# A change to a kernel

A Trainium2 kernel in raw Bass. Each change is traced through the code before it is run; then its result is given, and at the end why.

## The inputs

From the reference program:

~~~python
D_MODEL = 1024
BATCH = 1
SEQ = 512
DEPTH = 1
HEAD_DIM = 64
FOX_HEADS = 8
SB_HEADS = 4
POOL_GROUPS = 4
POOL_WINDOWS = (2, 4, 8, 16)
POOL_GROUP_DIM = 64
FOX_W = FOX_HEADS * HEAD_DIM
SB_W = SB_HEADS * HEAD_DIM
POOL_W = POOL_GROUPS * POOL_GROUP_DIM
D_MIX = FOX_W + POOL_W + SB_W
Q_BLOCK = 128
EPS = 1e-6
NEG = -1e30
IN_SPLITS = (
    FOX_W, FOX_W, FOX_W, FOX_W,
    FOX_HEADS,
    POOL_W, POOL_W,
    SB_W, SB_W, SB_W, SB_W,
)
D_IN = sum(IN_SPLITS)
DEPTH_2 = 2
N_A_LAYERS = DEPTH_2 // 2
N_B_LAYERS = DEPTH_2 - N_A_LAYERS
M_HEADS = 4
M_DV = D_MODEL // M_HEADS
M_DK = M_DV // 2
M_CHUNK = 64
GATE_CAP = 15.0
M_QK_W = M_HEADS * M_DK
M_V_W = M_HEADS * M_DV
M_IN_COLS = 2 * M_QK_W + 2 * M_V_W + 2 * M_HEADS
M_SPLITS = [M_QK_W, 2 * M_QK_W, 2 * M_QK_W + M_V_W, 2 * M_QK_W + 2 * M_V_W, 2 * M_QK_W + 2 * M_V_W + M_HEADS]
A_HEAD_DIM = 64
A_Q_HEADS = D_MODEL // A_HEAD_DIM
A_KV_HEADS = 4
A_GROUP = A_Q_HEADS // A_KV_HEADS
WINDOW = 128
PLE_DIM = 256
def setup_inputs(seed=0):
    out = dict(first_inputs(seed))
    for name, value in second_inputs(seed + 1).items():
        if name != "x":
            out[name + "_2"] = value
    return out
def setup_inputs(seed=0):
    import zlib
    import numpy as np
    out = dict(_drawn_inputs(seed))
    spreads = {}
    factors = {'norm_g': 4.388,
     'q_norm_g': 31.036,
     'k_norm_g': 26.308,
     'pool_scale': 22.882,
     'a_b_igate_2': 200.0,
     'a_head_norm_g_2': 200.0,
     'kv_b_2': 8.0,
     'b_b_q_2': 47.857,
     'b_sinks_2': 8.0,
     'b_b_o_2': 4.247,
     'ple_b_gate_2': 8.0,
     'a_b_fgate_2': 8.0}
    for name, (base, spread) in spreads.items():
        noise = np.random.default_rng([zlib.crc32(name.encode()), seed]).standard_normal(out[name].shape)
        drawn = base * np.exp(spread * noise) if base else spread * noise
        out[name] = __import__('jax').numpy.asarray(drawn.astype(out[name].dtype))
    for name, factor in factors.items():
        out[name] = (out[name] * factor).astype(out[name].dtype)
    return out
~~~

## The kernel

This version passes the check below. Parts that the changes do not touch are left out, as marked.

~~~python
from contextlib import ExitStack
import numpy as np
import concourse.bass as bass
from concourse import mybir
F32 = mybir.dt.float32
F32R = mybir.dt.float32r
I32 = mybir.dt.int32
BF16 = mybir.dt.bfloat16
ACT = mybir.ActivationFunctionType
ALU = mybir.AluOpType
P = 128
T = 512
NT = T // P
D = 1024
KD = D // P
D_FF = 4 * D
HALF_FF = D_FF // 2 // P
HD = 64
FOX_HEADS, SB_HEADS, POOL_GROUPS = 8, 4, 4
M_HEADS, M_DK, M_DV = 4, 128, 256
Q_HEADS = 16
POOL_WINDOWS = (2, 4, 8, 16)
PAD = POOL_WINDOWS[-1]
ROPE_DIM, ROPE_THETA = 16, 500000.0
ROPE_APART = 32
# ... lines 26 to 29 left out
RAW_SLOTS, W_SLOTS = 2, 4
# ... lines 31 to 50 left out
        self.first, self.tiles, self.per_tile, self.reader = first, tiles, per_tile, reader
        self.blocks = int(tiles * per_tile)
        self.last = first + self.blocks
        self.act_before, self.dve_before = act_before, dve_before
        self.before = act_before if reader == "act" else dve_before
# ... lines 56 to 68 left out
PLAN, N_BLOCKS = plan()
def constant_columns():
    r, c = np.arange(P)[:, None], np.arange(P)[None, :]
    half = ROPE_DIM // 2
# ... lines 73 to 95 left out
    at, cols = {}, []
    for name, a in parts.items():
        a = np.asarray(a, np.float32)
        at[name] = (sum(x.shape[1] for x in cols), a.shape[1])
# ... lines 100 to 111 left out
Q_ORDER = [(2 * g + half) * 4 + j for g in range(2) for j in range(4) for half in range(2)]
# ... lines 113 to 128 left out
def build(nc, x, weights, constants, params, positions, ple_in, out):
    with ExitStack() as ctx:
        def sb(name, shape, dt=F32, where=None):
            if where is None:
                return ctx.enter_context(nc.sbuf_tensor(name, shape, dt, side="right"))
            return where.enter_context(nc.sbuf_tensor(name, shape, dt, side="left"))
        def sem(name):
            return ctx.enter_context(nc.semaphore(name))
        X = sb("X", [P, KD, T])
        A_hi = sb("A_hi", [P, KD, T], F32R, ctx)
# ... lines 139 to 145 left out
        SQ = sb("SQ", [P, 2, T])
        MEAN = sb("MEAN", [P, T])
        COS, SIN = sb("COS", [P, T]), sb("SIN", [P, T])
        MIX = sb("MIX", [P, 2, T])
        SMALL = sb("SMALL", [P, 64])
# ... lines 151 to 158 left out
        with ExitStack() as part:
# ... lines 160 to 165 left out
            with ExitStack() as sub:
                R_hi, R_lo = sb("R_hi", [P, KD, T], F32R, sub), sb("R_lo", [P, KD, T], F32R, sub)
                RSTD = sb("RSTD", [P, T], F32, sub)
            G1 = sb("G1", [P, 8, T], F32, part)
            WIN, POOLED = sb("WIN", [P, 2, PAD + T], F32, part), MIX
            with ExitStack() as sub:
                NEG_C = sb("NEG_C", [P, FOX_HEADS, T], BF16, sub)
# ... lines 173 to 180 stand in the diff
            with ExitStack() as sub:
                SP_lo = sb("SP_lo", [P, 2, PACKED], F32R, sub)
                SP_hi = sb("SP_hi", [P, 2, PACKED], F32R, sub)
            with ExitStack() as sub:
                ANG, TURN = sb("ANG", [P, T], F32, sub), sb("TURN", [P, T], F32, sub)
                ROT_TMP = sb("ROT_TMP", [P, T], F32, sub)
        with ExitStack() as part:
# ... lines 188 to 193 left out
            DEC = sb("DEC", [P, M_HEADS, PACKED], F32, part)
            STATS = sb("STATS", [P, M_HEADS, NT, 6], F32, part)
            AGGR = sb("AGGR", [P, M_HEADS, NT, 2], F32, part)
            with ExitStack() as sub:
                MG = sb("MG", [36, 3, T], F32, sub)
                ROWS = sb("ROWS", [M_HEADS, 4, T], F32, sub)
                REST = sb("REST", [36, T], F32, sub)
                PARTS_B = sb("PARTS_B", [68, T], BF16, sub)
                SELECT_B = sb("SELECT_B", [68, M_HEADS * P], BF16, sub)
        with ExitStack() as part:
            QK3 = sb("QK3", [P, 10, T], F32, part)
            V3 = sb("V3", [P, NT, 2, P], F32, part)
# ... lines 206 to 212 stand in the diff
            H_lo = sb("H_lo", [P, HALF_FF, T], F32R, part)
            RELU = sb("RELU", [P, 2, T], F32, part)
            SQR = sb("SQR", [P, 2, T], F32, part)
# ... lines 216 to 220 left out
        PS = ctx.enter_context(nc.psum_tensor("PS", [P, 8, T], F32))
        def const(name, width=None, row=slice(None), skip=0):
            at, full = CONST_AT[name]
            return CONST[row, at + skip:at + skip + (width or full)]
# ... lines 225 to 231 left out
        w_in = [sem(f"w_in{s}") for s in range(RAW_SLOTS)]
# ... lines 233 to 236 left out
        by_act, by_dve = sums_read["act"], sums_read["dve"]
        a_hi, a_lo = sem("a_hi"), sem("a_lo")
# ... lines 239 to 247 left out
        turned = sem("turned")
# ... lines 249 to 254 left out
        mix_ready = sem("mix_ready")
# ... lines 256 to 264 left out
        sb_scored, sb_soft, sb_sp1, sb_sp_hi, sb_sp_lo, sb_summed, sb_att, sb_weighed = (
            sem("sb_" + n) for n in ("scored", "soft", "sp1", "sp_hi", "sp_lo", "summed", "att", "weighed"))
        m_tanh, m_capped, m_soft, m_log_f, m_shifted, m_rows, m_cols_turned, m_cols = (
            sem("m_" + n) for n in ("tanh", "capped", "soft", "log_f", "shifted", "rows", "cols_turned", "cols"))
        m_spread, m_dec, m_scored, m_w, m_weighed, m_var, m_sd, m_normed, m_turned = (
            sem("m_" + n) for n in ("spread", "dec", "scored", "w", "weighed", "var", "sd", "normed", "turned"))
# ... lines 271 to 276 left out
        class Attention:
            def __init__(self, name, pairs, per_pair, keys, column):
# ... lines 279 to 281 left out
                self.maxed = sem(name + "_maxed")
                self.sink_in = sem(name + "_sink_in")
                self.sinked = sem(name + "_sinked")
                self.exped = sem(name + "_exped")
                self.turned = sem(name + "_turned")
                self.read_by_act = sem(name + "_read_by_act")
# ... lines 288 to 296 stand in the diff
        def fox_keys(i):
            return 0, (i + 1) * P
# ... lines 299 to 307 stand in the diff
        def fox_width(g):
            return sum(width for at, i, width in fox_blocks(g))
        FOX = Attention("fox", 4, 3, fox_keys, lambda i, h: 2 * i + h)
# ... lines 311 to 320 stand in the diff
            at = PARAM_AT["sinks"][0] + 2 * p
            return PARAM[:, at:at + 2]
        def packed_scores(h, j=None, skip=0):
            banks = PS[:, 3:6, :] if h % 2 == 0 else PS[:, 0:3, :]
            flat = banks.rearrange("p b t -> p (b t)")
            return flat[:, 0:PACKED] if j is None else flat[:, PACKED_AT[j] + skip:PACKED_AT[j] + T - j * P]
# ... lines 327 to 342 left out
        def mixed1(k):
            return QK[:, k, :] if not isinstance(k, int) or k < 4 else G1[:, k, :]
# ... lines 345 to 365 left out
        A_STAGE = {n: i for i, n in enumerate(["norm", "mixed1", "x1", "mixed2", "ln0", "ln1", "ple0", "mixed3",
# ... lines 367 to 369 left out
        def _(sp):
# ... lines 371 to 378 left out
            def fetch(n, s):
                if early(n, RAW_SLOTS):
                    return
                sp.wait_ge(w_lo, n - RAW_SLOTS + 1)
                sp.dma_start(W_raw[:, s, :], weights[n]).then_inc(w_in[s], 16)
            grouped(sp, N_BLOCKS, fetch, RAW_SLOTS)
            for i in range(KD - 1):
                sp.wait_ge(by_dve, PLAN["gate1"].before + i + 1)
# ... lines 387 to 389 left out
            sp.wait_ge(by_dve, PLAN["gate1"].before + KD)
# ... lines 391 to 393 left out
        def _(pool):
            def split(n, s, use):
                r = s % RAW_SLOTS
                pool.wait_ge(w_in[r], 16 * (use + 1))
                if not early(n, W_SLOTS):
                    pool.wait_ge(block_done, n - W_SLOTS + 1)
                pool.tensor_tensor(HOLD[:, 1 + s:2 + s], HOLD[:, 0:1], HOLD[:, 0:1], ALU.add)
                pool.tensor_scalar(W_hi[:, s, :], W_raw[:, r, :], 1.0, 1.0, ALU.mult, ALU.mult).then_inc(w_hi, 1)
# ... lines 402 to 417 stand in the diff
                        between=None, by_halves=False, apart=False, order=range(KD)):
                ph = PLAN[phase]
# ... lines 420 to 424 left out
                def low_products(k):
                    if k == 0 and apart:
                        pe.wait_ge(x1_lo, 1)
                    else:
                        pe.wait_ge(a_lo, ready_at + k + (0 if apart else 1))
# ... lines 430 to 471 left out
                def tile(i, j):
# ... lines 473 to 486 left out
                    for b in range(per):
                        slot = (ph.first + j * per + b) % W_SLOTS
                        pe.wait_ge(w_lo, i * per + (ph.first + b + 1))
                        for count, k in enumerate(order):
# ... lines 491 to 495 left out
                            first, last = at == 0, at == per * KD - 1
# ... lines 497 to 531 left out
            def window_values(between):
                ph, banks = PLAN["v3"], VALUE_BANKS["v3"]
                def multiply(b, t, k):
# ... lines 535 to 537 left out
                    first, last = k == 0 and t % 2 == 0, k == KD - 1
# ... lines 539 to 626 left out
            def head_norm(i):
# ... lines 628 to 630 left out
                if i >= 2:
                    pe.wait_ge(qk_normed, i - 1)
# ... lines 633 to 652 stand in the diff
                def scores(g):
                    p = g // 3
                    if g >= 2:
                        pe.wait_ge(FOX.exped, 2 * (g - 1))
                    elif g == 1:
                        pe.wait_ge(by_act, PLAN["v1"].before + 2)
# ... lines 659 to 668 left out
                    for at, i, width in fox_blocks(g):
                        for h in range(2):
                            mm = pe.matmul(PS[:, score_bank(g, h), at + width - P:at + width], IDENT_B[:], FOX_MASK_B[:],
                                           start=False, stop=True, skip_group_check=True)
                    mm.then_inc(FOX.scored, 1)
# ... lines 674 to 715 stand in the diff
                    if g == 0:
                        pe.wait_ge(window_set, 1)
                        pe.wait_ge(roped, 3)
                        pe.wait_ge(by_act, PLAN["rope3"].before + 8)
                    elif g == 1:
                        pe.wait_ge(roped, 10)
                    else:
                        pe.wait_ge(SWA.exped, 4 * (g - 1))
# ... lines 724 to 726 left out
                    for i in (2 * c, 2 * c + 1):
                        first, width = swa_keys(i)
                        for h in range(2):
                            half = slice(h * HD, h * HD + HD)
                            mm = pe.matmul(PS[:, score_bank(g, h), window_columns(i)], QK3[half, p + 2, i * P:i * P + P],
                                           QK3[half, p // 4, first:first + width], start=False, stop=True,
                                           skip_group_check=True)
                    mm.then_inc(SWA.scored, 1)
# ... lines 735 to 741 stand in the diff
                        pe.wait_ge(by_dve, PLAN["v3"].before + v + 1)
                    for at in range(0, 2 * SWA.width(v), P):
                        mm = pe.transpose(PS[:, 6 + v % 2, at:at + P], PR3[:, v % 4, at:at + P], const("ident"))
                    mm.then_inc(SWA.turned, 1)
# ... lines 746 to 773 stand in the diff
                pe.matmul(PS[:, 7 - c, :], PARAM[:, at:at + P], POOLED[:, c, :], start=True, stop=True).then_inc(pool_done, 1)
            def late_tile(i, bank, tiles=range(KD)):
                ph = PLAN["late1"]
                slot = (ph.first + i) % W_SLOTS
                pe.wait_ge(w_lo, ph.first + i + 1)
                for k in tiles:
                    w = slice(k * P, k * P + P)
                    pe.matmul(PS[:, bank, :], W_hi[:, slot, w], A_hi[:, k, :], start=k == 0, stop=False)
                    pe.matmul(PS[:, bank, :], W_lo[:, slot, w], A_hi[:, k, :], start=False, stop=False)
                    done = pe.matmul(PS[:, bank, :], W_hi[:, slot, w], A_lo[:, k, :], start=False, stop=k == KD - 1)
                if tiles[-1] == KD - 1:
                    done.then_inc(block_done, 1)
            def turn_late_values(i):
                pe.wait_ge(by_act, PLAN["late1"].before + 1 + i)
                for t in range(NT):
                    mm = pe.transpose(PS[:, 6 + i, t * P:t * P + P], SQ[:, i, t * P:t * P + P], const("ident"))
                mm.then_inc(turned, 1)
            def stick_breaking():
                def scores(c):
                    if c == 0:
                        pe.wait_ge(mix_ready, KD + FOX_HEADS // 2)
# ... lines 795 to 806 left out
                def sums(h):
                    def add(part, j):
# ... lines 809 to 823 left out
                def weigh(c):
                    pe.wait_ge(sb_att_later, 2 * c + 2)
                    for j in (1, 2, 3, 0):
                        if j == 0:
                            pe.wait_ge(sb_att, 2 * c + 2)
                        for h in (2 * c, 2 * c + 1):
                            half = slice(h % 2 * HD, h % 2 * HD + HD)
                            mm = pe.matmul(PS[half, 6 + c, j * P:T], V1[:, j, 4 + c, half], packed(ATT, h % 2, j),
                                           start=j == 1, stop=j == 0, skip_group_check=True)
                    mm.then_inc(sb_weighed, 1)
# ... lines 834 to 878 left out
            def matrix_memory():
                def scores(h):
                    if h >= 2:
                        pe.wait_ge(m_w, h)
                    for j in (1, 3, 2, 0):
                        if h == 0 and j == 0:
                            pe.wait_ge(by_act, PLAN["out2"].act_before)
                        mm = pe.matmul(memory_scores(h, j), MQK[:, 2 * h + 1, j * P:j * P + P], MQK[:, 2 * h, j * P:T],
                                       start=j != 3, stop=True, skip_group_check=True)
                    mm.then_inc(m_scored, 1)
                def weigh(h):
                    pe.wait_ge(m_w, h + 1)
                    for i in range(NT):
                        if h == M_HEADS - 1 and i == NT - 1:
                            turn_memory(2)
                        if NT * h + i >= 5:
                            pe.wait_ge(m_normed, NT * h + i - 4)
                        for j in range(i + 1):
                            mm = pe.matmul(memory_out_and_sum(h, i), packed(DEC, h, j, (i - j) * P, P), V2[:, j, h, :],
                                           start=j == 0, stop=j == i)
                        mm.then_inc(m_weighed, 1)
# ... lines 900 to 1001 left out
        def _(act):
# ... lines 1003 to 1010 left out
            def split(source, k, stage, ready, at):
                act.wait_ge(ready, at)
                act.activation(A_hi[:, k, :], source, ACT.Copy).then_inc(a_hi, 1)
# ... lines 1014 to 1079 left out
            def sb_pool(i, bank, at):
                if i < 2:
                    act.activation(SBQ[:, i, :], bank, ACT.Copy, scale=QK_SCALE).then_inc(by_act, 1)
                elif i < 4:
                    act.activation(SBK[:, i - 2, :], bank, ACT.Copy).then_inc(by_act, 1)
                else:
                    act.activation(PX[:, i - 4, PAD:], bank, ACT.Copy).then_inc(by_act, 1)
            def token_values(phase, finished, dst):
                ph = PLAN[phase]
                for t in range(NT):
                    if t < NT - 1:
                        act.wait_ge(finished, t + 1)
                    else:
                        act.wait_ge(block_done, ph.last)
                    groups = dst(t).shape[1]
                    act.activation(dst(t), PS[:, VALUE_BANKS[phase][t], :].rearrange("p (g c) -> p g c", g=groups),
                                   ACT.Copy).then_inc(by_act, 1)
            def into(dst, func, bias=None):
                def step(i, bank, at):
# ... lines 1099 to 1120 stand in the diff
                def copy(g):
                    width = fox_width(g)
                    act.wait_ge(FOX.turned, 2 * g + 1)
# ... lines 1124 to 1142 stand in the diff
                    act.wait_ge(SWA.maxed, v // 2 + 1)
                    if v >= 4:
                        act.wait_ge(SWA.turned, v - 3)
                    act.activation(PR3[:, v % 4, h * width:h * width + width], PS[:, score_bank(v // 2, h), window_columns(i)],
                                   ACT.Exp, bias=SMALL[:, at:at + 1],
                                   accum_out=sum_columns(p)[:, at:at + 1]).then_inc(SWA.exped, 1)
                def copy(v):
                    width = 2 * SWA.width(v)
                    act.wait_ge(SWA.turned, v + 1)
# ... lines 1152 to 1176 stand in the diff
                    later = slice(PACKED_AT[1], PACKED)
                    act.wait_ge(sb_summed, 2 * h + 1)
                    act.activation(ATT[:, h % 2, later], packed_scores(h)[:, later], ACT.Exp).then_inc(sb_att_later, 1)
                    act.wait_ge(sb_summed, 2 * h + 2)
                    act.activation(packed(ATT, h % 2, 0), packed_scores(h, 0), ACT.Exp).then_inc(sb_att, 1)
# ... lines 1182 to 1194 left out
                def softplus_hi(h):
                    act.wait_ge(sb_sp1, h + 1)
                    act.activation(packed(SP_hi, h % 2), packed(ATT, h % 2), ACT.Copy).then_inc(sb_sp_hi, 1)
# ... lines 1198 to 1227 left out
                split(mixed1(6), 6, 1, mix_ready, KD + 5)
                late_silu(4, 4)
                for k, count in ((7, 6), (4, 7), (5, 8)):
                    split(mixed1(k), k, 1, mix_ready, KD + count)
            def late_value(i):
# ... lines 1233 to 1239 stand in the diff
                act.wait_ge(by_act, PLAN["qk2"].act_before + 1)
                act.activation(MG[:, 1, :], MG[:, 0, :], ACT.Tanh, scale=1.0 / CAP).then_inc(m_tanh, 1)
                act.wait_ge(m_capped, 1)
# ... lines 1243 to 1245 left out
                act.activation(ROWS[:, 3, :], MG[fg, 1, :], ACT.Copy).then_inc(m_shifted, 1)
            def memory_columns():
# ... lines 1248 to 1250 left out
                act.activation(MCOL[:, :, 1, :], cols[:, :, 1, :], ACT.Exp, scale=-2.0).then_inc(m_cols, 1)
                act.wait_ge(m_cols, 1)
            def decays(heads):
                for h in heads:
                    act.wait_ge(m_spread, h + 1)
                    plain = spread_bank(h)
                    for j in range(NT):
# ... lines 1258 to 1260 left out
                        last = act.activation(packed(DEC, h, j, 0, P), PS[:, plain + 1, j * P:j * P + P], ACT.Exp, bias=u)
                    last.then_inc(m_dec, 1)
            def matrix_memory():
                load_table(ACT.Sqrt)
                def normed(h, half):
# ... lines 1266 to 1269 left out
                    for i in (2 * half, 2 * half + 1):
                        act.activation(H2F[:, h, i, :], memory_out(h, i), ACT.Identity,
                                       scale=SMALL[:, 12 + 4 * h + i:13 + 4 * h + i],
                                       bias=SMALL[:, 48 + i:49 + i]).then_inc(m_normed, 1)
                def mixed(f):
                    split(MIX[:, f % 2, :], f, 3, mix_ready, 16 + f + 1)
# ... lines 1276 to 1365 left out
            def rope(i, bank, at):
                if i >= 2:
                    act.wait_ge(roped, i - 1)
                for to in range(0, P, ROPE_APART):
                    rows, swapped = slice(to, to + ROPE_APART), slice(to ^ ROPE_APART, (to ^ ROPE_APART) + ROPE_APART)
                    last = act.activation(PS[rows, 4 + i % 2, :], bank[swapped], ACT.Identity,
# ... lines 1372 to 1432 left out
        def _(dve):
            own = Own(dve, dve_own)
            def low_part(k, stage_at, source, count=None):
                dve.wait_ge(a_hi, (k if count is None else count) + (stage_at + 1))
                dve.tensor_tensor(A_lo[:, k, :], source, A_hi[:, k, :].bitcast(F32), ALU.subtract).then_inc(a_lo, 1)
# ... lines 1438 to 1538 left out
            def fox_qk():
                for i in range(2):
                    head_low(i)
                for i in range(8):
                    inverse = PS[:, 4 + i % 2, :]
# ... lines 1544 to 1557 left out
            def window_values(g):
# ... lines 1559 to 1563 left out
                else:
                    dve.wait_ge(block_done, ph.last)
                dve.tensor_tensor(V3[:, 2 * g:2 * g + 2, :, :].rearrange("p t a b -> p t (a b)"),
                                  PS[:, VALUE_BANKS["v3"][g], :].rearrange("p (t c) -> p t c", t=2), bias,
                                  ALU.add).then_inc(by_dve, 1)
            def forgetting_attention():
                def maxima(g):
                    blocks, bank = fox_blocks(g), score_bank(g, 0)
                    raw_at, neg_at = 32 + 4 * (g % 2), FOX.column(blocks[0][1], 0)
                    dve.wait_ge(FOX.scored, g + 1)
                    for n, (at, i, width) in enumerate(blocks):
                        last = dve.tensor_reduce(SMALL[:, raw_at + 2 * n:raw_at + 2 * n + 2],
                                                 PS[:, bank:bank + 2, at:at + width], mybir.AxisListType.X, ALU.max)
                    last.then_inc(FOX.scores_read, 1)
                    dve.wait_ge(FOX.scores_read, g + 1)
                    columns = 2 * len(blocks)
                    dve.tensor_scalar(SMALL[:, neg_at:neg_at + columns], SMALL[:, raw_at:raw_at + columns], -1.0, None,
                                      ALU.mult).then_inc(FOX.maxed, 1)
                def copy(g):
                    width = fox_width(g)
                    dve.wait_ge(FOX.turned, 2 * g + 2)
# ... lines 1585 to 1610 stand in the diff
                dve.memset(WINDOW_B[:, 0:P], NEG)
                dve.tensor_copy(WINDOW_B[:, P:2 * P], CONST[:, at + P:at + 2 * P])
                dve.tensor_copy(WINDOW_B[:, 2 * P:6 * P].rearrange("p (n c) -> p n c", n=2),
# ... lines 1614 to 1620 stand in the diff
                    raw = SMALL[:, at:at + 4].rearrange("p (h s) -> p h s", h=2)
                    bank = score_bank(g, 0)
                    dve.wait_ge(SWA.scored, g + 1)
# ... lines 1624 to 1630 stand in the diff
                    width = 2 * SWA.width(v)
                    dve.wait_ge(SWA.turned, v + 1)
# ... lines 1633 to 1679 stand in the diff
                    own(dve.memset(WIN[:, :, 0:PAD], 0.0))
                src, dst = PX[:, c, :], 0
                steps = POOL_WINDOWS[2 * c + 1].bit_length() - 1
                for s in range(steps):
                    rows = slice(HD, P) if s == steps - 1 else slice(0, P)
# ... lines 1685 to 1689 left out
                wide, narrow = 1 - dst, dst
# ... lines 1691 to 1703 left out
            def stick_breaking():
# ... lines 1705 to 1713 left out
                def low(k):
                    low_part(k, KD, mixed1(k), OUT1_ORDER.index(k))
                def mix(c):
                    dve.wait_ge(sb_weighed, c + 1)
                    dve.tensor_tensor(mixed1(6 + c), PS[:, 6 + c, :], G1[:, 6 + c, :], ALU.mult).then_inc(mix_ready, 1)
# ... lines 1719 to 1782 left out
            def layer_norm(n, stage_at):
                total, square, var = SMALL[:, 44:48], SMALL[:, 52:56], SMALL[:, 56:60]
# ... lines 1785 to 1877 left out
            def matrix_memory():
# ... lines 1879 to 1886 left out
                def statistics(h, half):
                    den, var, blocks = small("r", h, half), small("sd", h, half), slice(2 * half, 2 * half + 2)
# ... lines 1889 to 1901 left out
                def scales(h, half):
                    s, shift, blocks = small("sd", h, half), SMALL[:, 48 + 2 * half:50 + 2 * half], slice(2 * half, 2 * half + 2)
# ... lines 1904 to 1913 left out
                def mix(f):
                    dve.wait_ge(m_turned, f + 1)
                    mix_slot(f, 24)
                    dve.scalar_tensor_tensor(out=MIX[:, f % 2, :], in0=PS[:, TURNED_BANK[f], :], scalar=param("head_g", f),
                                             in1=O2[:, f, :], op0=ALU.mult, op1=ALU.mult).then_inc(mix_ready, 1)
# ... lines 1919 to 1955 left out
                dve.tensor_copy(IDENT_B[:], const("ident"))
# ... lines 1957 to 1960 left out
                dve.tensor_scalar(NEG_SINK[:], PARAM[:, PARAM_AT["sinks"][0]:PARAM_AT["sinks"][0] + Q_HEADS], -1.0, None,
                                  ALU.mult)
# ... lines 1963 to 2004 left out
def lay_out(a):
# ... lines 2006 to 2014 left out
    half, rest = ROPE_DIM // 2, ROPE_DIM + ROPE_APART - ROPE_DIM // 2
# ... lines 2016 to 2027 left out
        half = D_FF // 2
# ... lines 2029 to 2037 left out
    def col(v, at=0):
# ... lines 2039 to 2047 left out
    sinks = np.broadcast_to(a["b_sinks_2"][0][np.array(Q_ORDER)][None, :], (P, Q_HEADS))
# ... lines 2049 to 2084 left out
~~~

## The check

Each version is built for the chip and then run in the instruction-level simulator with its race detector on. The run must end, and the outputs must be finite and agree with the reference within bounds. A version can fail by a data race, a semaphore race, a deadlock, NaN or inf, wrong values, a read of memory that it has not written, or a refusal by the build. The simulator fills memory that was never written with NaN and refuses most reads of bytes that still belong to an earlier tile. The race detector takes semaphore waits and drains, with what follows from them, as order. Queue order serves between TensorE's matmuls and transposes, except in the row-tile case below; on another engine it does not order a compute instruction's write after an earlier compute instruction's read, whatever the distance. It also counts as data races, when nothing orders them, two engines on one PSUM bank and 32-partition quadrant, reads included; two matmuls from different row tiles of one tiling mode into one bank and quadrant; and two Pool instructions in which different Q7 cores both read or both write the same 16 partitions, the cores being counted from each operand's start partition. A wait on an engine's compute instruction covers its earlier compute instructions. Most reads of SBUF or PSUM bytes last written under another tensor's name are refused, padding included.

## Change 1, to the kernel above

~~~diff
--- before.py
+++ after.py
@@ -173,8 +173,7 @@
                 with ExitStack() as prelude:
                     FF = sb("FF", [FOX_HEADS, 3, T], F32, prelude)
                     FF_PART = sb("FF_PART", [FOX_HEADS, 3, T], BF16, prelude)
-                PR, PT = sb("PR", [P, 2, T], F32, sub), sb("PT", [P, 4, T], F32, sub)
-                SHARE, TO_TURN = sb("SHARE", [P, T], F32, sub), sb("TO_TURN", [P, T], F32, sub)
+                PR, PT = sb("PR", [P, 4, T], F32, sub), sb("PT", [P, 4, T], F32, sub)
                 MINUS_R = sb("MINUS_R", [P, 2, P], F32R, sub)
             with ExitStack() as sub:
                 ATT = sb("ATT", [P, 2, PACKED], F32, sub)
@@ -206,7 +205,6 @@
             RAWQ = sb("RAWQ", [P, 2, T], F32, part)
             PR3, PT3 = sb("PR3", [P, 4, T], F32, part), sb("PT3", [P, 4, T], F32, part)
             WINDOW_B = sb("WINDOW_B", [P, 6 * P], BF16, part)
-            SHARE3 = sb("SHARE3", [P, T], F32, part)
             B_hi, B_lo = sb("B_hi", [P, KD, T], F32R, part), sb("B_lo", [P, KD, T], F32R, part)
         with ExitStack() as part:
             H_hi = sb("H_hi", [P, HALF_FF, T], F32R, part)
@@ -288,9 +286,7 @@
                 self.read_by_dve = sem(name + "_read_by_dve")
                 self.weighed = sem(name + "_weighed")
                 self.inverted = sem(name + "_inverted")
-                self.widened = sem(name + "_widened")
-                self.spread = sem(name + "_spread")
-                self.shared = sem(name + "_shared")
+                self.scaled = sem(name + "_scaled")
                 self.steps = per_pair * pairs
             def width(self, v):
                 return self.keys(v % NT)[1]
@@ -299,9 +295,9 @@
         def swa_keys(i):
             return (0, P) if i == 0 else ((i - 1) * P, 2 * P)
         MEAN_AT, RSTD_AT = 48, 60
-        O_BANK, SPREAD_BANK = 1, 0
-        def share_bank(S, p):
-            return 6 if S is SWA and p == SWA.pairs - 1 else SPREAD_BANK
+        LATE_BANK = 0
+        def out_bank(p):
+            return 1 - p % 2
         FOX_GROUPS = [[(0, 0), (P, 1)], [(0, 2)], [(0, 3)]]
         def fox_blocks(g):
             return [(at, i, (i + 1) * P) for at, i in FOX_GROUPS[g % 3]]
@@ -311,10 +307,14 @@
         SWA = Attention("swa", 8, NT, swa_keys, lambda i, h: NT * h + i)
         def window_columns(i):
             return slice(i % 2 * 2 * P + (P if i == 0 else 0), (i % 2 + 1) * 2 * P)
+        def fox_slot(g, h):
+            return 2 * (g % 2) + h
         def score_bank(v, h):
             return 2 + 2 * (v % 2) + h
         def sum_columns(p):
             return SMALL[:, 16 + 8 * (p % 2):24 + 8 * (p % 2)]
+        def of_group(at, g):
+            return SMALL[:, at:at + 2 * NT].rearrange("p (h i) -> p h i", h=2)[:, :, 2 * (g % 2):2 * (g % 2) + 2]
         def sink_pair(p, neg=False):
             if neg:
                 return NEG_SINK[:, 2 * p:2 * p + 2]
@@ -402,16 +402,44 @@
                 pool.wait_ge(w_hi, n + 1)
                 pool.tensor_tensor(W_lo[:, s, :], W_raw[:, r, :], W_hi[:, s, :].bitcast(F32),
                                    ALU.subtract).then_inc(w_lo, 1)
+            def splits(first, last):
+                uses = W_SLOTS // RAW_SLOTS
+                whole, end = -(-first // W_SLOTS), last // W_SLOTS
+                for n in range(first, min(last, whole * W_SLOTS)):
+                    split(n, n % W_SLOTS, n // RAW_SLOTS)
+                if whole < end:
+                    with pool.Fori(whole, end) as g:
+                        for s in range(W_SLOTS):
+                            split(g * W_SLOTS + s, s, g * uses + s // RAW_SLOTS)
+                for n in range(max(first, end * W_SLOTS), last):
+                    split(n, n % W_SLOTS, n // RAW_SLOTS)
+            def scale(rows, column):
+                return pool.tensor_scalar(rows, rows, column, None, ALU.mult)
+            def fox_shares():
+                for g in range(FOX.steps):
+                    pool.wait_ge(FOX.inverted, g + 1)
+                    for h in range(2):
+                        for first, i, width in fox_blocks(g):
+                            at = FOX.column(i, h)
+                            last = scale(PR[:, fox_slot(g, h), first:first + width], sum_columns(g // 3)[:, at:at + 1])
+                        last.then_inc(FOX.scaled, 1)
+            def window_shares():
+                for v in range(SWA.steps):
+                    p, i, width = v // NT, v % NT, SWA.width(v)
+                    if v % 2 == 0:
+                        pool.wait_ge(SWA.inverted, v // 2 + 1)
+                    for h in range(2):
+                        at = SWA.column(i, h)
+                        last = scale(PR3[:, v % 4, h * width:h * width + width], sum_columns(p)[:, at:at + 1])
+                    last.then_inc(SWA.scaled, 1)
             pool.memset(HOLD[:], 0.0).then_inc(hold_set, 1)
             pool.wait_ge(hold_set, 1)
-            uses = W_SLOTS // RAW_SLOTS
-            for n in range(W_SLOTS):
-                split(n, n, n // RAW_SLOTS)
-            with pool.Fori(1, N_BLOCKS // W_SLOTS) as g:
-                for s in range(W_SLOTS):
-                    split(g * W_SLOTS + s, s, g * uses + s // RAW_SLOTS)
-            for n in range(N_BLOCKS // W_SLOTS * W_SLOTS, N_BLOCKS):
-                split(n, n % W_SLOTS, n // RAW_SLOTS)
+            splits(0, W_SLOTS)
+            splits(W_SLOTS, PLAN["late1"].first + 3)
+            fox_shares()
+            splits(PLAN["late1"].first + 3, PLAN["out3"].first + 2)
+            window_shares()
+            splits(PLAN["out3"].first + 2, N_BLOCKS)
         @block.tensor
         def _(pe):
             def product(phase, hi, lo, ready, ready_at, beside=None, woven=False,
@@ -633,20 +661,12 @@
                 bank = PS[:, beside_bank(i), :]
                 pe.matmul(bank, HEAD_MEAN_R[:], SQ_hi[:, i % 2, :], start=True, stop=False)
                 pe.matmul(bank, HEAD_MEAN_R[:], SQ_lo[:, i % 2, :], start=False, stop=True).then_inc(qk_ms, 1)
-            def spread_inverse(S, p):
-                wide = TO_TURN[:] if S is FOX else RAWQ[:, 0, :]
-                pe.wait_ge(S.widened, p + 1)
-                if S is FOX and p == 0:
-                    pe.wait_ge(by_act, PLAN["late1"].before + 1)
-                for i in range(NT):
-                    mm = pe.transpose(PS[:, share_bank(S, p), i * P:i * P + P], wide[:, i * P:i * P + P], const("ident"))
-                mm.then_inc(S.spread, 1)
             def weigh_step(S, p, i, values, moving):
                 keys_from, width = S.keys(i)
                 for j in range(width // P):
                     for h in range(2):
                         half = slice(h * HD, h * HD + HD)
-                        mm = pe.matmul(PS[half, O_BANK, i * P:i * P + P], values(p, keys_from // P + j)[:, half],
+                        mm = pe.matmul(PS[half, out_bank(p), i * P:i * P + P], values(p, keys_from // P + j)[:, half],
                                        moving(h, j * P), start=j == 0, stop=(j + 1) * P == width, skip_group_check=True)
                 return mm
             def forgetting_attention():
@@ -674,42 +694,44 @@
                 def copied(g, h):
                     pe.wait_ge(FOX.read_by_dve if h else FOX.read_by_act, g + 1)
                 def transposes(g, h):
-                    pe.wait_ge(FOX.exped, 2 * g + h + 1)
+                    pe.wait_ge(FOX.scaled, 2 * g + h + 1)
                     if g:
                         copied(g - 1, h)
                     elif h == 0:
                         pe.wait_ge(by_act, PLAN["v1"].before + NT)
                     for at in range(0, fox_width(g), P):
-                        mm = pe.transpose(PS[:, 6 + h, at:at + P], PR[:, h, at:at + P], const("ident"))
+                        mm = pe.transpose(PS[:, 6 + h, at:at + P], PR[:, fox_slot(g, h), at:at + P], const("ident"))
                     mm.then_inc(FOX.turned, 1)
                 def weigh(g):
                     p = g // 3
                     copied(g, 0)
                     copied(g, 1)
-                    if g % 3 == 0 and p:
-                        pe.wait_ge(mix_ready, KD + p)
+                    if g == 3:
+                        pe.wait_ge(by_act, PLAN["late1"].before + 1)
+                    if g % 3 == 0 and p >= 2:
+                        pe.wait_ge(mix_ready, KD + p - 1)
                     for first, i, width in fox_blocks(g):
                         mm = weigh_step(FOX, p, i, lambda p, j: V1[:, j, p, :],
                                         lambda h, at: PT[:, 2 * (g % 2) + h, first + at:first + at + P])
                     mm.then_inc(FOX.weighed, 1)
                 scores(0)
                 scores(1)
-                late_tile(0, SPREAD_BANK)
+                late_tile(0, LATE_BANK)
                 for g in range(FOX.steps):
+                    if g + 2 < FOX.steps:
+                        scores(g + 2)
                     if g == FOX.steps - 1:
-                        pe.wait_ge(FOX.exped, 2 * g)
-                        late_tile(1, 2, range(0, 2))
+                        late_tile(1, 2, range(1, 2))
+                    if g:
+                        weigh(g - 1)
+                    if g == FOX.steps - 2:
+                        pe.wait_ge(FOX.exped, 2 * (g + 1))
+                        late_tile(1, 2, range(0, 1))
                     transposes(g, 0)
                     transposes(g, 1)
-                    if g:
-                        weigh(g - 1)
-                        if g % 3 == 0:
-                            spread_inverse(FOX, g // 3 - 1)
-                    if g + 2 < FOX.steps:
-                        scores(g + 2)
+                late_tile(1, 2, range(2, 4))
                 weigh(FOX.steps - 1)
-                spread_inverse(FOX, FOX.pairs - 1)
-                late_tile(1, 2, range(2, KD))
+                late_tile(1, 2, range(4, KD))
             def window_attention():
                 def scores(g):
                     p, c = g // 2, g % 2
@@ -735,7 +757,7 @@
                 def copied(v):
                     pe.wait_ge(SWA.read_by_dve if v % 2 else SWA.read_by_act, v // 2 + 1)
                 def transposes(v):
-                    pe.wait_ge(SWA.exped, 2 * v + 2)
+                    pe.wait_ge(SWA.scaled, v + 1)
                     if v >= 2:
                         copied(v - 2)
                     else:
@@ -746,28 +768,23 @@
                 def weigh(v):
                     p, i = v // NT, v % NT
                     copied(v)
-                    if i == 0 and p:
-                        pe.wait_ge(mix_ready, 3 * KD + p)
+                    if i == 0 and p >= 2:
+                        pe.wait_ge(a_lo, KD * A_STAGE["mixed3"] + p - 1)
                     width = SWA.width(v)
                     weigh_step(SWA, p, i, lambda p, j: V3[:, j, p // 4, :],
                                lambda h, at: PT3[:, v % 4, h * width + at:h * width + at + P]).then_inc(SWA.weighed, 1)
                 scores(0)
                 window_values(lambda: scores(1))
                 for g in range(2 * SWA.pairs):
-                    transposes(2 * g)
-                    if g == 0:
-                        scores(2)
-                    transposes(2 * g + 1)
+                    if g + 2 < 2 * SWA.pairs:
+                        scores(g + 2)
                     if g:
                         weigh(2 * g - 2)
                         weigh(2 * g - 1)
-                        if g % 2 == 0:
-                            spread_inverse(SWA, g // 2 - 1)
-                    if 0 < g < 2 * SWA.pairs - 2:
-                        scores(g + 2)
+                    transposes(2 * g)
+                    transposes(2 * g + 1)
                 weigh(SWA.steps - 2)
                 weigh(SWA.steps - 1)
-                spread_inverse(SWA, SWA.pairs - 1)
             def pool_product(c):
                 pe.wait_ge(pooled, c + 1)
                 at = PARAM_AT["w_pool"][0] + c * P
@@ -1099,22 +1116,14 @@
                     b = {} if bias is None else {"bias": param(bias, i)}
                     act.activation(dst(i), bank, func, **b).then_inc(by_act, 1)
                 return step
-            def widen(S, p):
-                order = "p (i h) -> p i h" if S is FOX else "p (h i) -> p i h"
-                columns = sum_columns(p).rearrange(order, h=2).unsqueeze(3).broadcast_to([P, NT, 2, HD])
-                act.wait_ge(S.inverted, p + 1)
-                if p:
-                    act.wait_ge(S.spread, p)
-                wide = TO_TURN[:] if S is FOX else RAWQ[:, 0, :]
-                act.activation(wide.rearrange("p (i h c) -> p i h c", i=NT, h=2), columns, ACT.Copy).then_inc(S.widened, 1)
             def forgetting_attention():
                 def exponent(g, h):
                     act.wait_ge(FOX.maxed, g + 1)
-                    if g:
-                        act.wait_ge(FOX.turned, 2 * g + h - 1)
+                    if g >= 2:
+                        act.wait_ge(FOX.turned, 2 * g + h - 3)
                     for first, i, width in fox_blocks(g):
                         at = FOX.column(i, h)
-                        last = act.activation(PR[:, h, first:first + width], PS[:, score_bank(g, h), first:first + width],
+                        last = act.activation(PR[:, fox_slot(g, h), first:first + width], PS[:, score_bank(g, h), first:first + width],
                                               ACT.Exp, bias=SMALL[:, at:at + 1],
                                               accum_out=sum_columns(g // 3)[:, at:at + 1])
                     last.then_inc(FOX.exped, 1)
@@ -1124,19 +1133,19 @@
                     if g >= 2:
                         act.wait_ge(FOX.weighed, g - 1)
                     act.activation(PT[:, 2 * (g % 2), 0:width], PS[:, 6, 0:width], ACT.Copy).then_inc(FOX.read_by_act, 1)
+                exponent(0, 0)
+                exponent(0, 1)
                 for g in range(FOX.steps):
-                    exponent(g, 0)
-                    exponent(g, 1)
+                    if g + 1 < FOX.steps:
+                        exponent(g + 1, 0)
+                        exponent(g + 1, 1)
                     if g == 0:
                         late_value(0)
-                    elif g % 3 == 0:
-                        widen(FOX, g // 3 - 1)
                     copy(g)
-                widen(FOX, FOX.pairs - 1)
             def window_attention():
                 def mixed(p):
-                    act.wait_ge(mix_ready, 3 * KD + p + 1)
-                    act.activation(A_hi[:, p, :], MIX[:, 0, :], ACT.Copy).then_inc(a_hi, 1)
+                    act.wait_ge(SWA.weighed, NT * (p + 1))
+                    act.activation(A_hi[:, p, :], PS[:, out_bank(p), :], ACT.Copy).then_inc(a_hi, 1)
                 def exponent(v, h):
                     p, i, width = v // NT, v % NT, SWA.width(v)
                     at = SWA.column(i, h)
@@ -1152,25 +1161,21 @@
                     if v >= 4:
                         act.wait_ge(SWA.weighed, v - 3)
                     act.activation(PT3[:, v % 4, 0:width], PS[:, 6, 0:width], ACT.Copy).then_inc(SWA.read_by_act, 1)
+                def exponents(g):
+                    for v in (2 * g, 2 * g + 1):
+                        for h in range(2):
+                            exponent(v, h)
+                    act.wait_ge(SWA.sink_in, g + 1)
+                    sinks = of_group(8, g)
+                    act.activation(sinks, sinks, ACT.Exp).then_inc(SWA.sinked, 1)
+                exponents(0)
                 for g in range(2 * SWA.pairs):
                     p, c = g // 2, g % 2
-                    exponent(2 * g, 0)
-                    if g >= 2:
-                        copy(2 * g - 2)
-                    exponent(2 * g, 1)
-                    exponent(2 * g + 1, 0)
-                    exponent(2 * g + 1, 1)
-                    if g == 1:
-                        copy(0)
+                    if g + 1 < 2 * SWA.pairs:
+                        exponents(g + 1)
+                    copy(2 * g)
                     if c == 0 and p:
-                        widen(SWA, p - 1)
-                    if c:
-                        act.wait_ge(SWA.sink_in, p + 1)
-                        act.activation(SMALL[:, 8:16], SMALL[:, 8:16], ACT.Exp).then_inc(SWA.sinked, 1)
-                        if p:
-                            mixed(p - 1)
-                copy(SWA.steps - 2)
-                widen(SWA, SWA.pairs - 1)
+                        mixed(p - 1)
                 mixed(SWA.pairs - 1)
             def stick_breaking():
                 def weights(h):
@@ -1233,7 +1238,7 @@
                 ph = PLAN["late1"]
                 act.wait_ge(qk_ms, 8)
                 act.wait_ge(block_done, ph.first + i + 1)
-                act.activation(SQ[:, i, :], PS[:, (SPREAD_BANK, 2)[i], :], ACT.Copy).then_inc(by_act, 1)
+                act.activation(SQ[:, i, :], PS[:, (LATE_BANK, 2)[i], :], ACT.Copy).then_inc(by_act, 1)
             def memory_gates_in(bank):
                 act.activation(MG[:, 0, :], bank[0:36], ACT.Identity, bias=param("b_gates", 0, slice(0, 36))).then_inc(by_act, 1)
             def memory_gates():
@@ -1585,26 +1590,24 @@
                     if g >= 2:
                         dve.wait_ge(FOX.weighed, g - 1)
                     dve.tensor_copy(PT[:, 2 * (g % 2) + 1, 0:width], PS[:, 7, 0:width]).then_inc(FOX.read_by_dve, 1)
-                def inverse(p):
-                    dve.wait_ge(FOX.exped, 2 * 3 * (p + 1))
-                    dve.reciprocal(sum_columns(p), sum_columns(p)).then_inc(FOX.inverted, 1)
+                def inverse(g):
+                    blocks = fox_blocks(g)
+                    at = FOX.column(blocks[0][1], 0)
+                    columns = sum_columns(g // 3)[:, at:at + 2 * len(blocks)]
+                    dve.wait_ge(FOX.exped, 2 * (g + 1))
+                    dve.reciprocal(columns, columns).then_inc(FOX.inverted, 1)
                 def mix(p):
-                    dve.wait_ge(FOX.spread, p + 1)
-                    dve.tensor_tensor(SHARE[:], PS[:, SPREAD_BANK, :], G1[:, p, :], ALU.mult).then_inc(FOX.shared, 1)
-                    dve.wait_ge(FOX.shared, p + 1)
                     dve.wait_ge(FOX.weighed, 3 * (p + 1))
-                    dve.tensor_tensor(mixed1(p), PS[:, O_BANK, :], SHARE[:], ALU.mult).then_inc(mix_ready, 1)
+                    dve.tensor_tensor(mixed1(p), PS[:, out_bank(p), :], G1[:, p, :], ALU.mult).then_inc(mix_ready, 1)
+                maxima(0)
+                maxima(1)
                 for g in range(FOX.steps):
-                    p, c = g // 3, g % 3
-                    maxima(g)
-                    if g:
-                        copy(g - 1)
-                    if c == 0 and p:
-                        inverse(p - 1)
-                    if c == 1 and p:
-                        mix(p - 1)
-                copy(FOX.steps - 1)
-                inverse(FOX.pairs - 1)
+                    inverse(g)
+                    if g + 2 < FOX.steps:
+                        maxima(g + 2)
+                    copy(g)
+                    if g % 3 == 0 and g:
+                        mix(g // 3 - 1)
                 mix(FOX.pairs - 1)
             def set_window():
                 at = CONST_AT["band_mask"][0]
@@ -1614,7 +1617,6 @@
                                 const("band_mask").unsqueeze(1).broadcast_to([P, 2, 2 * P])).then_inc(window_set, 1)
             def window_attention():
                 stage_at = KD * A_STAGE["mixed3"]
-                by_head = lambda at: SMALL[:, at:at + 2 * NT].rearrange("p (h i) -> p h i", h=2)
                 def maxima(g):
                     p, c = g // 2, g % 2
                     at = 32 + 4 * c
@@ -1624,7 +1626,7 @@
                     dve.tensor_reduce(raw, PS[:, bank:bank + 2, :].rearrange("p b (s c) -> p b s c", s=2),
                                       mybir.AxisListType.X, ALU.max).then_inc(SWA.scores_read, 1)
                     dve.wait_ge(SWA.scores_read, g + 1)
-                    dve.scalar_tensor_tensor(out=by_head(0)[:, :, 2 * c:2 * c + 2], in0=raw, scalar=-1.0,
+                    dve.scalar_tensor_tensor(out=of_group(0, g), in0=raw, scalar=-1.0,
                                              in1=sink_pair(p, True).unsqueeze(2).broadcast_to([P, 2, 2]), op0=ALU.mult,
                                              op1=ALU.min).then_inc(SWA.maxed, 1)
                 def copy(v):
@@ -1633,47 +1635,33 @@
                     if v >= 4:
                         dve.wait_ge(SWA.weighed, v - 3)
                     dve.tensor_copy(PT3[:, v % 4, 0:width], PS[:, 7, 0:width]).then_inc(SWA.read_by_dve, 1)
-                def sinks(p):
-                    dve.wait_ge(SWA.maxed, 2 * (p + 1))
-                    dve.tensor_tensor(by_head(8), by_head(0), sink_pair(p).unsqueeze(2).broadcast_to([P, 2, NT]),
+                def sinks(g):
+                    dve.wait_ge(SWA.maxed, g + 1)
+                    dve.tensor_tensor(of_group(8, g), of_group(0, g), sink_pair(g // 2).unsqueeze(2).broadcast_to([P, 2, 2]),
                                       ALU.add).then_inc(SWA.sink_in, 1)
-                def inverse(p):
-                    total = sum_columns(p)
-                    dve.wait_ge(SWA.sinked, p + 1)
-                    own(dve.tensor_tensor(total, total, SMALL[:, 8:16], ALU.add))
+                def inverse(g):
+                    total = of_group(16 + 8 * (g // 2 % 2), g)
+                    dve.wait_ge(SWA.sinked, g + 1)
+                    own(dve.tensor_tensor(total, total, of_group(8, g), ALU.add))
                     own.wait()
                     dve.reciprocal(total, total).then_inc(SWA.inverted, 1)
-                def mix(p):
-                    dve.wait_ge(SWA.spread, p + 1)
-                    dve.tensor_copy(SHARE3[:], PS[:, share_bank(SWA, p), :]).then_inc(SWA.shared, 1)
-                    dve.wait_ge(SWA.shared, p + 1)
-                    if p:
-                        dve.wait_ge(a_lo, stage_at + p)
-                    dve.wait_ge(SWA.weighed, NT * (p + 1))
-                    dve.tensor_tensor(MIX[:, 0, :], PS[:, O_BANK, :], SHARE3[:], ALU.mult).then_inc(mix_ready, 1)
-                maxima(0)
-                maxima(1)
+                def low(p):
+                    low_part(p, stage_at, PS[:, out_bank(p), :])
+                for g in (0, 1):
+                    maxima(g)
+                    sinks(g)
                 window_values(0)
                 window_values(1)
                 for g in range(2 * SWA.pairs):
                     p, c = g // 2, g % 2
-                    if g >= 2:
-                        maxima(g)
-                    if c:
-                        sinks(p)
-                    if g:
-                        copy(2 * g - 1)
+                    inverse(g)
+                    if g + 2 < 2 * SWA.pairs:
+                        maxima(g + 2)
+                        sinks(g + 2)
+                    copy(2 * g + 1)
                     if c == 0 and p:
-                        inverse(p - 1)
-                    if c and p:
-                        mix(p - 1)
-                    if c == 0 and p >= 2:
-                        low_part(p - 2, stage_at, MIX[:, 0, :])
-                copy(SWA.steps - 1)
-                inverse(SWA.pairs - 1)
-                low_part(SWA.pairs - 2, stage_at, MIX[:, 0, :])
-                mix(SWA.pairs - 1)
-                low_part(SWA.pairs - 1, stage_at, MIX[:, 0, :])
+                        low(p - 1)
+                low(SWA.pairs - 1)
             def pool(c):
                 if c == 0:
                     dve.wait_ge(by_act, PLAN["sbfg1"].act_before + 7)
~~~

### Trace

1. Hunks in order.
 - PR becomes [P,4,T]; SHARE and TO_TURN go (4+8+2+2 KiB becomes 8+8 KiB). SHARE3 goes.
 - Semaphores widened, spread and shared go; scaled comes.
 - O_BANK, SPREAD_BANK and share_bank go; LATE_BANK = 0 and out_bank(p) = 1 - p%2 come, with fox_slot and of_group.
 - Pool: splits, fox_shares, window_shares; five calls.
 - PE: spread_inverse goes; weigh_step writes out_bank(p); both attention loops are reordered; late tile 1 goes in pieces to bank 2.
 - ACT: widen goes; exponents run one group ahead; mixed reads PSUM; late_value uses LATE_BANK.
 - DVE: inverse per group, a single-multiply fox mix, low(p) from PSUM; maxima two groups ahead.

2. Space. 16 KiB stays 16 KiB before MINUS_R, and SHARE3 only shrinks. PR slots 2 and 3 now lie over the prelude's FF and FF_PART. Their first writer is exponent(1,h), behind maxed >= 2, hence scored >= 2, hence PE work after the earlier prelude products. PE and DVE prelude reads are covered; ACT's own reads there sit in left-out lines.

3. Pool arithmetic. splits(0,4): whole = 0, end = 1, so Fori(0,1) with n = g*4+s. Before, these four had Python integers and `early` skipped the wait. If `early` is false for a loop value, `wait_ge(block_done, n - 3)` asks for -3, -2, -1, 0. A signed comparison passes at once; an unsigned one would hang. `early` is left out, and the Trainium skill does not say how such a value compares. It stays open as a secondary risk. splits(4, late1.first+3) has whole = 1, then loop and tail without repetition. An unaligned range inside one quad would be emitted twice, but the later ranges cross many weight blocks.

4. Can Pool stall before fox_shares? Its last block is late1.first+2, needing block_done >= late1.first-1, a count due before late1. Late tile 1 needs w_lo = late1.first+2, already given. Before window_shares the last block is out3.first+1, needing out3.first-2 blocks done, which the products before v3's two blocks supply if v3 directly precedes out3. No cycle appears.

5. Fox loop. ACT issues exponents 0, then at trip g exponents g+1. exponent(g,h) waits turned >= 2g+h-3, which is transposes(g-2,h), the last user of fox_slot(g,h). At g=2,h=0 that is 1; at g=11,h=1 it is 20. Pool scales after inverted g+1, DVE inverts after exped 2(g+1), and PE transposes after scaled 2g+h+1. All data edges exist. Pool cannot read PSUM, and both its operands are SBUF; the column has one scalar per partition. All eight cores keep their own 16 partitions.

6. Fox progress. PE trip 0: scores(2) needs exped 2, given before ACT's loop. Transposes(0) need Pool, which needs inverse(0), and that needs only exped 2. Trip 5: scores(7) needs exped 12, made at ACT trip 4; the exponents of ACT trip 5 need turned 10, made at PE trip 4. Trip 11: no new scores, and scaled 23 and 24 follow inverse(11). It flows to the end.

7. Is the late tile begun out of order? Textually range(1,2) stands first, but it runs at g=11 while range(0,1) runs at g=10. The order is k=0, 1, 2-3, 4-7, so start=True comes first. At g=10 exped >= 22 clears group 10 from bank 2; group 11 uses banks 4 and 5.

8. Fox SMALL columns. maxima(g+2) rewrites the negatives of group g-1, after inverse(g) waited exped 2(g+1). The raw slot repeats at distance two, closed through maxed, ACT and exped. Inverse for group 0 covers columns 0-3, group 1 covers 4-5, group 2 covers 6-7.

9. Fox output banks. Pair 0 uses bank 1 and pair 1 bank 0. weigh(3) waits by_act late1.before+1, so late_value(0) has read bank 0. Pair 2 waits mix_ready KD+1 and pair 3 KD+2, exactly mixes 0 and 1. Pair 3 ends in bank 0; stick-breaking scores(0) waits mix_ready KD+4 before going on.

10. Window data. scores(2) waits exped 4, scores(15) waits 56. exponent(v) waits turned v-3 for the same PR3 slot; transposes wait scaled v+1. ACT's exponents(g+1) need turned 2g at most, already produced at trip g-1. sinks(g) precede the ACT wait sink_in g+1. inverse(g) waits sinked g+1, adds, waits on its own semaphore, and inverts. maxima(g+2) and sinks(g+2) then rewrite closed columns. No deadlock.

11. Window output banks inside the loop. mixed(p) waits weighed 4(p+1) and reads out_bank(p). low(p) waits a_hi and reads the same bank, so ACT and DVE are ordered. weigh for pair 2 waits a_lo stage+1 (low(0)), and pair 7 waits stage+6 (low(5)). Both hold.

12. What guards the last pair against out3? Pair 7 is accumulated in bank 1 - 1 = 0, read by mixed(7) and then low(7) after PE's weigh(31). The removed code had `return 6 if S is SWA and p == SWA.pairs - 1 else SPREAD_BANK`. Within the attention, bank 0 was already safe for pair 7's spread: weigh(28) waited 3*KD+7, the mix of pair 6. So the exception served a user after the attention: out3, with its first accumulation in bank 0. Out3 consumes A_hi[0], A_hi[1] and so on as they become ready, so its first matmul there needs only early parts of stage mixed3, not part 7. Bank 1 was harmless for pair 7, since a later tile follows part 7.

13. Run that boundary. After weigh(31) PE has no wait left inside window_attention; spread_inverse(7) and its widened wait are gone. Stage parts 0-5 are surely ready, and Pool has prepared out3.first and out3.first+1 ahead. A start=True product at k=0 into bank 0 would meet ACT's A_hi[7] copy and DVE's low(7) on the same bank, with all quadrants shared. The PSUM page makes a TensorE write beside another engine's read a collision and demands a semaphore by bank. No printed wait lies between. The out3 bank choice and its call are left out, so the removed exception is evidence rather than proof.

14. mix_ready no longer rises in this attention; printed later waits above 3*KD were changed. Unseen ones cannot be judged.

15. Weighing. The loops, slots and counts close. Strongest is the missing protection of bank 0 at the handover to out3, which the old bank-6 exception supplied. Next is the negative wait in Fori(0,1). The forecast is a PSUM data race between out3's first tile and the readers of pair 7, with real doubt because the tile's bank line is unseen.

Verdict before the run: it fails with a data race (chance of passing: 42 in 100).

### Result

The version failed with a data race.

~~~text
PsumBankConflict: PSUM bank conflict (core 0): Activation READ(PS) and the earlier PE WRITE(PS) both use PSUM bank 0, partitions 0-31, and nothing orders them: the earlier instruction is PE instruction #4690 and engine Activation is only synchronized with PE instructions through #4689.
Prior Instruction I-5571 :  PE Matmult wait:S[a_lo]>=57 out=[dt.float32@PS_set:[[4096, 128], [1, 512]]] in=[dt.float32r@A_hi_set:[[4096, 128], [1, 512]], dt.float32r@W_hi_set:[[4096, 128], [1, 128]]] start_tensor_calc=True stop_tensor_calc=False tile_size=(128, 128) tile_position=(0, 0) 
Current Instruction I-8692 : ACT Activation wait:S[swa_weighed]>=32 out=[dt.float32r@A_hi_set+3584:[[4096, 128], [1, 512]]] in=[dt.float32@PS_set:[[4096, 128], [1, 512]], 0, 1, 0] func=ActivationFunctionType.Copy  update:S[a_hi]++1
~~~

## Trying a fix

Steps 12 and 13 found this fault. PE #4690 is out3's first product into bank 0 behind `S[a_lo]>=57`, which is part 0 of stage mixed3. The ACT copy behind `swa_weighed>=32` is `mixed(7)`. The wait has to cover part 7, at 64.

~~~diff
--- before.py
+++ after.py
@@ -786,4 +786,5 @@
                 weigh(SWA.steps - 2)
                 weigh(SWA.steps - 1)
+                pe.wait_ge(a_lo, KD * A_STAGE["mixed3"] + SWA.pairs)
             def pool_product(c):
                 pe.wait_ge(pooled, c + 1)
~~~

`low(7)` waits for the `a_hi` of `mixed(7)`, reads bank 0 and then raises `a_lo` to 64. The new wait therefore puts both readers before every out3 write, whatever its bank. No cycle arises: after weighed reaches 32, neither reader needs PE, and Pool has finished `window_shares`. The remaining risk is a later fault that the run did not reach, such as an unseen wait on `mix_ready` or a bank in left-out lines. Chance of passing: 80 in 100.

The patched version passed the check.

The pass confirms the order on bank 0, in the simulator only; the patched version was not run on a chip. The patch cures the fault. It gives up the overlap of out3's early products with the last pair's two readers. Another place to mend is the last pair's output bank; the removed `share_bank` line set only the last pair's spread apart from bank 0. That #4690 is out3's and that "every out3 write" follows the wait rests on left-out lines, and is likely.

## Why change 1 failed

The PSUM page of the Trainium skill gives the deciding rule: two engines on one bank and quadrant collide unless something orders them. Before the change, pair 7's output lay in `O_BANK` 1 and its spread in bank 6, so bank 0 was free for the next phase. A chip could report `PSUM_COLLISION`, return wrong reads or lose pair 7's output.

The trace in hindsight. Steps 12 and 13 decided it. One number in step 1 is false: it counts five Pool calls, but the diff has six, four of `splits` and one each of `fox_shares` and `window_shares`; nothing rests on it. Out3's bank in step 12 was inferred from the removed exception, its line being left out; the message makes it near certain. The second doubt, step 3's possible waits of -3 to 0 in `Fori(0,1)`, applies to the patched version too, which ran to the end, so it causes no failure in the simulator. Step 2's unseen ACT reads of the prelude and step 14's unseen `mix_ready` waits raise nothing there either.

To carry over. When PSUM outputs start alternating banks and a special bank for the last item disappears, find which bank the last item ends in and check that the next phase's first write to the same quadrants of that bank, start or not, is ordered after every reader there, not merely after its own first operand is ready.
